# A change to a kernel

A Trainium2 kernel in raw Bass. Each change is traced through the code before it is run; then its result is given, and at the end why.

## The inputs

From the reference program:

~~~python
D_MODEL = 2048
BATCH = 1
SEQ = 256
DEPTH = 2
PLE_DIM = 256
EPS = 1e-6
RW_HEAD_DIM = 64
RW_WIDTH = D_MODEL // 4
RW_HEADS = RW_WIDTH // RW_HEAD_DIM
RW_DECAY_RANK = 32
RW_AAA_RANK = 32
RW_GATE_RANK = 96
RW_LN_EPS = 64e-5
RW_COLS = 3 * RW_WIDTH + RW_DECAY_RANK + RW_AAA_RANK + RW_GATE_RANK
GD_HEAD_DIM = 128
GD_WIDTH = 3 * D_MODEL // 8
GD_HEADS = GD_WIDTH // GD_HEAD_DIM
GD_CONV = 5
GD_CHUNK = 64
GD_COLS = 4 * GD_WIDTH + 4 * GD_HEADS
ML_V_DIM = 128
ML_QK_DIM = 64
ML_WIDTH = D_MODEL - RW_WIDTH - GD_WIDTH
ML_HEADS = ML_WIDTH // ML_V_DIM
ML_CHUNK = 64
ML_GATE_CAP = 15.0
ML_COLS = 2 * ML_HEADS * ML_QK_DIM + 2 * ML_WIDTH + 4 * ML_HEADS
N_IN = RW_COLS + GD_COLS + ML_COLS
D_FF = 11 * D_MODEL // 4
FFN_CONV = 3
kernel_name = "hybrid_rwkv7_gdn_mlstm_encoder"
~~~

The reference program's inputs, by name, type and shape:

~~~text
x: float32 [1, 256, 2048]
p: float32 [2, 1, 256, 256]
norm_mix: float32 [2, 2048]
w_in: float32 [2, 2048, 7120]
rw_shift_mu: float32 [2, 2, 1696]
rw_w0: float32 [2, 2, 512]
rw_w2: float32 [2, 2, 32, 512]
rw_a0: float32 [2, 2, 512]
rw_a2: float32 [2, 2, 32, 512]
rw_g2: float32 [2, 96, 512]
rw_k_k: float32 [2, 512]
rw_k_a: float32 [2, 512]
rw_r_k: float32 [2, 8, 64]
rw_ln_g: float32 [2, 512]
rw_ln_b: float32 [2, 512]
gd_conv_w: float32 [2, 5, 2304]
gd_a_log: float32 [2, 2, 6]
gd_dt_bias: float32 [2, 2, 6]
gd_norm_g: float32 [2, 128]
ml_i_bias: float32 [2, 2, 6]
ml_f_bias: float32 [2, 2, 6]
ml_norm_g: float32 [2, 768]
w_out: float32 [2, 2048, 2048]
norm_ffn: float32 [2, 2048]
w_up: float32 [2, 2048, 11264]
ffn_conv_w: float32 [2, 3, 11264]
ffn_conv_b: float32 [2, 11264]
w_down: float32 [2, 5632, 2048]
norm_ple: float32 [2, 2048]
w_ple_gate: float32 [2, 2048, 2048]
w_ple_proj: float32 [2, 256, 2048]
norm_final: float32 [2048]
~~~

## The kernel

This version passes the check below. Parts that the changes do not touch are left out, as marked.

~~~python
from contextlib import ExitStack
import math
import concourse.bass as bass
# ... lines 4 to 9 stand in the diff
ACT = mybir.ActivationFunctionType
AX_X = mybir.AxisListType.X
P = 128
# ... lines 13 to 16 left out
def trunk(nc, x, p, norm_mix, w_in, rw_shift_mu, rw_w0, rw_w2, rw_a0, rw_a2, rw_g2, rw_k_k, rw_k_a,
# ... lines 18 to 20 left out
    DEPTH, D, N_IN = w_in.shape
    T = x.shape[1]
    NT = T // P
    KT = D // P
    RW = rw_w0.shape[2]
    RC = RW // P
    RD, RG = rw_w2.shape[2], rw_g2.shape[1]
    GH = gd_a_log.shape[2]
    GW = GH * P
    MH = ml_i_bias.shape[2]
    MW = MH * P
    GP, MP = GH // 2, MH // 2
    TAPS, FTAPS = gd_conv_w.shape[1], ffn_conv_w.shape[1]
    FF = w_down.shape[1]
# ... lines 35 to 41 stand in the diff
    MT_C0 = MQ_C0 + MH * P
    GT_W, MT_W = GW + 4 * GH, 2 * MW + 4 * MH
    assert MT_C0 + MT_W == N_IN
    blocks = [("rw", b, RW_C0 + RW * b, [P] * RC) for b in range(3)]
# ... lines 46 to 48 left out
    blocks += [("mlq", b, MQ_C0 + 3 * P * b, [P] * 3) for b in range(MH // 3)]
# ... lines 50 to 65 stand in the diff
                    ("fbias", 2 * FT), ("mu_wa", 2), ("mu_g", 2)):
        rows[name] = NR
# ... lines 68 to 104 stand in the diff
        headones = sb("headones", [P, P])
# ... lines 106 to 109 left out
        pred = [sb(f"pred{d}", [P, 4, P], BF16) for d in range(2)]
# ... lines 111 to 151 stand in the diff
            rw_u rw_uf rw_state rw_s0 rw_pv2 rw_rf2 rw_u2 rw_uf2 rw_y rw_yc rw_var rw_rstd rw_done
            gd_sp gd_ln gd_gl gd_cum gd_cumc gd_exp gd_silu gd_sq gd_ssq gd_rn gd_vt gd_vtc gd_qk gd_kt gd_ktc gd_sc
            gd_gb gd_arg gd_d gd_dm gd_nt gd_rhs gd_u gd_uf gd_state gd_s0 gd_ks gd_rs gd_us gd_usc gd_y gd_yc
# ... lines 155 to 161 stand in the diff
        FIRST = (0, NT - 1)
        LAST_COL = (P - 1, 0)
        LEV = LEVELS - 1
        def bc(ap, n):
            return ap.unsqueeze(2).to_broadcast([ap.shape[0], ap.shape[1], n])
        def bmid(ap, n):
            return ap.unsqueeze(1).to_broadcast([ap.shape[0], n, ap.shape[1]])
        w_in_v = w_in.rearrange("l (k p) n -> l p k n", p=P)
        w_out_v = w_out.rearrange("l (k p) n -> l p k n", p=P)
        w_up_v = w_up.rearrange("l (k p) n -> l p k n", p=P)
        w_down_v = w_down.rearrange("l (k p) n -> l p k n", p=P)
        w_pg_v = w_ple_gate.rearrange("l (k p) n -> l p k n", p=P)
# ... lines 174 to 207 left out
        def ml_diag(d):
            flat = scores[d][:, :, :, :].rearrange("p a b c -> p (a b c)")
# ... lines 210 to 219 stand in the diff
                sp.dma_start(H[:, t, :], x[0, t * P:(t + 1) * P, :]).then_inc(S["h_in"], 16)
# ... lines 221 to 227 stand in the diff
                sp.wait_ge(S["mixp_free"], L + 1)
                for r, tile, p0, k, src in row_pieces():
                    a = src(L)[r:r + k, :]
                    sp.dma_start(prow[p0:p0 + k, tile, 0:a.shape[1]], a).then_inc(S["rows_in"], 16)
                for dst, src in mixer_params(L):
                    sp.dma_start(dst, src).then_inc(S["mixp_in"], 16)
                for i, b in enumerate(blocks):
                    if i == 1:
                        sp.wait_ge(S["ut_ready"], L * 24 + 8)
# ... lines 237 to 255 stand in the diff
                    for k in range(FT // KS):
                        load(SL_DOWN + FT // KS * i + k,
                             w_down_v[L, :, KS * k:KS * k + KS, 512 * i:512 * i + 512], 512, base)
                for i in range(NO):
# ... lines 260 to 267 stand in the diff
                sp.wait_ge(S["fin_out"], t + 1)
                sp.dma_start(out[0, t * P:(t + 1) * P, :], YB[:, t, :]).then_inc(S["out_done"], 16)
            sp.wait_ge(S["out_done"], 16 * NT)
        @block.gpsimd
        def _(pool):
# ... lines 273 to 290 left out
            for m in range(LEVELS):
                b = 1 << m
                for d in range(2):
# ... lines 294 to 296 left out
                    lo, nb = (b, 0)[d], P // (2 * b)
# ... lines 298 to 306 left out
            with pool.Fori(0, DEPTH) as L:
                with pool.Fori(0, GP) as i:
                    n = pool.snap(L * (2 * GP) + i * 2)
                    for d in range(2):
# ... lines 311 to 313 left out
                        pool.tensor_tensor(scores[d][:, 1, :, :], scores[d][:, 1, :, :], bmid(incl[d][:], 4),
                                           ALU.mult).then_inc(S["gd_dm"], 1)
                with pool.Fori(0, MP) as i:
                    n = pool.snap(L * (2 * MP) + i * 2)
                    for d in range(2):
                        pool.wait_ge(S["ml_d"], n + (d + 1))
                        dg = ml_diag(d)
# ... lines 321 to 330 stand in the diff
                return pe.matmul(o_, a, b, start=start, stop=stop, skip_group_check=True)
# ... lines 332 to 360 stand in the diff
                for d in range(2):
# ... lines 362 to 367 left out
                for lv in range(LEV):
# ... lines 369 to 376 left out
                    for d in range(2):
# ... lines 378 to 383 left out
                        for j in range(4):
# ... lines 385 to 391 stand in the diff
                    last = turn(ps[j // 4][:, (j % 4) * P:(j % 4 + 1) * P], prow[:, j, :])
                last.then_inc(S["par_turned"], 1)
# ... lines 394 to 420 stand in the diff
                for j in range(2):
# ... lines 422 to 623 left out
                        last.then_inc(S["ml_num"], 1)
# ... lines 625 to 649 stand in the diff
                pe.wait_ge(S["pin_in"], L * 16 + 16)
# ... lines 651 to 653 left out
                last.then_inc(S["p_turned"], 1)
                pe.wait_ge(S["pt_ready"], L + 1)
                def before(i):
                    if i >= 2:
                        pe.wait_ge(S["ple_done"], L * NO + (i - 1))
                def after(i):
                    if i == 0:
                        pe.wait_ge(S["proj_in"], L * 16 + 16)
                    for t in range(NT):
                        for k in range(PLE // P):
# ... lines 664 to 670 stand in the diff
            def a(o_, i_, f, **kw):
                return act.activation(o_, i_, f, **kw)
            def rms(q):
                act.wait_ge(S["h_ready"], q)
# ... lines 675 to 677 left out
                a(small[:, 2:2 + NT], small[:, 0:NT], ACT.Sqrt, scale=1.0 / D, bias=epsb[:, 0:1]).then_inc(S["rms_ready"], 1)
# ... lines 679 to 682 left out
            def t1(m2):
                for d in range(2):
                    act.wait_ge(S["inv_t1p"], m2 + (d + 1))
                    a(mono(TN[d][:, :, :], 4), ps[4 * d + 1][:, :], ACT.Copy).then_inc(S["inv_tn1"], 1)
                ml = act.snap(m2 * LEV)
                for lv in range(LEV - 1):
# ... lines 689 to 702 stand in the diff
                        elif kind == "lora":
# ... lines 704 to 709 left out
                act.wait_ge(S["blk_evac"], L * NB + 4)
                a(zlora[0:RD, 0, :], zlora[0:RD, 0, :], ACT.Tanh)
                a(zlora[0:RG, 1, :], zlora[0:RG, 1, :], ACT.Sigmoid).then_inc(S["lora_act"], 1)
# ... lines 713 to 724 left out
                with act.Fori(0, RC) as c:
# ... lines 726 to 739 left out
                    for src, dst, k, done in (("rw_u", uf, 0, "rw_uf"), ("rw_pv2", rf, 1, "rw_rf2"), ("rw_u2", uf, 1, "rw_uf2")):
                        for d in range(2):
                            bank = {"rw_u": ps[4 * d][:, 0:P], "rw_pv2": ps[4 * d + 2][:, 0:P], "rw_u2": ps[4 * d][:, P:2 * P]}[src]
# ... lines 743 to 789 left out
                a(zmt[:, :, MW:2 * MW], zmt[:, :, MW:2 * MW], ACT.Sigmoid).then_inc(S["ml_sig"], 1)
                act.wait_ge(S["ml_backc"], L + 1)
                a(gates[:, 2, :, :], gates[:, 1, :, :], ACT.Exp, scale=-1.0).then_inc(S["ml_expm"], 1)
                with act.Fori(0, MP) as i:
                    n = act.snap(L * MP + i)
                    n2 = act.snap(n * 2)
                    for d in range(2):
                        act.wait_ge(S["ml_arg"], n2 + (d + 1))
# ... lines 798 to 810 stand in the diff
                            last = a(up_buf(g)[:, c, :], ps[4 * g + c][:, 0:T], ACT.Identity, scale=par[:, ds(i * 4 + tap, 1)],
                                     bias=par[:, ds(i * 4 + bias, 1)])
                        last.then_inc(S["up_vact" if g else "up_gact"], 1)
# ... lines 814 to 822 stand in the diff
                        last = a(mono(TN[t][:, :, :], 4), ps[4 * (i % 2) + t][:, :], ACT.Sigmoid)
                    last.then_inc(S["ple_sig"], 1)
            rms(3 * DEPTH + 1)
        @block.vector
        def _(v):
            v.wait_ge(S["consts"], 1)
            v.wait_ge(S["h_in"], 16 * NT)
            v.sem_inc(S["h_ready"], 1)
            MUL, ADD, SUB, MAX, MIN = ALU.mult, ALU.add, ALU.subtract, ALU.max, ALU.min
            def norm(q):
                v.wait_ge(S["rms_ready"], q)
                v.reciprocal(small[:, 4:4 + NT], small[:, 2:2 + NT])
# ... lines 835 to 846 stand in the diff
                        off, w = taps[k]
                        lo, hi = max(0, -off), T - max(0, off)
                        last = v.scalar_tensor_tensor(z[:, lo:hi], psum[:, lo + off:hi + off], w, z[:, lo:hi], MUL, ADD)
                    if k < len(groups[0][2]) - 1:
                        v.drain()
# ... lines 852 to 858 stand in the diff
                last.then_inc(S["h_ready"], 1)
            def invert(m2, nt):
                for d in range(2):
                    v.tensor_tensor(TT[d][:, :, :], nt(d), bmid(lev[1 - d][:, 0, :], 4), MUL).then_inc(S["inv_t1"], 1)
# ... lines 863 to 871 left out
            def head_out(i, n, fam, gain, gate, col):
# ... lines 873 to 885 left out
                                           gate(t), MUL)
# ... lines 887 to 892 stand in the diff
                v.drain().then_inc(S["row_free"], 1)
                for dst, m0, m1, k in ((0, rows["mu"], rows["mu"] + 3 * RC, 3 * RC), (3 * RC, rows["mu_wa"], rows["mu_wa"] + 1, 1),
                                       (3 * RC + 1, rows["mu_g"], rows["mu_g"] + 1, 1)):
                    v.tensor_tensor(mu_mid[:, dst:dst + k], par[:, m0:m0 + k], par[:, m1:m1 + k], ADD)
# ... lines 897 to 913 stand in the diff
                        groups = []
                        for c, w in enumerate(tiles):
# ... lines 916 to 924 left out
                                cols = [(-1, m), (1, m + 1)]
# ... lines 926 to 932 stand in the diff
                        else:
                            zt, w = (zgt, GT_W // 2) if kind == "gdt" else (zmt, MT_W // 4)
# ... lines 935 to 940 stand in the diff
                    n = v.snap(L * RC + c)
# ... lines 942 to 950 left out
                    for d in range(2):
# ... lines 952 to 954 left out
                        for t in range(NT):
                            o_, i_ = cs[d][:, t * P:(t + 1) * P], sw[:, t * P:(t + 1) * P]
                            if d:
                                o_, i_ = o_[:, ::-1], i_[:, ::-1]
# ... lines 959 to 1038 left out
                    v.tensor_tensor(YB[:, :, ds(c * P, P)], tt, sgate[:, :, ds(c * P, P)], MUL).then_inc(S["rw_done"], 1)
# ... lines 1040 to 1162 left out
                with v.Fori(0, MP) as i:
# ... lines 1164 to 1208 left out
                    v.tensor_tensor(OL, OL, OT, ADD)
# ... lines 1210 to 1225 stand in the diff
                            taps = [(k - FTAPS // 2, par[:, ds(i * 4 + (rows["fconv"] + k * 2 * FT + FT * g + c), 1)])
# ... lines 1227 to 1244 stand in the diff
                        s_ = mono(TN[t][:, :, :], 4)
# ... lines 1246 to 1250 left out
                    last.then_inc(S["ple_done"], 1)
                v.drain().then_inc(S["h_ready"], 1)
            v.wait_ge(S["rms_ready"], 3 * DEPTH + 1)
# ... lines 1254 to 1256 left out
            for t in range(NT):
                v.scalar_tensor_tensor(YB[:, t, :], H[:, t, :], small[:, 4 + t:5 + t], Z[:, 0:D], MUL, MUL).then_inc(S["fin_out"], 1)
# ... lines 1259 to 1262 left out
def kernel(**inputs):
    import numpy as _np
# ... lines 1265 to 1271 stand in the diff
        arrays[f"in_{name}_dram"] = a
        args.append(nc.dram_tensor(f"in_{name}_dram", a.shape, _mybir.dt.from_np(a.dtype), kind="ExternalInput").ap())
    shape = _np.asarray(inputs["x"]).shape
# ... lines 1275 to 1278 left out
~~~

## The check

Each version is built for the chip and then run in the instruction-level simulator with its race detector on. The run must end, and the outputs must be finite and agree with the reference within bounds. A version can fail by a data race, a semaphore race, a deadlock, NaN or inf, wrong values, a read of memory that it has not written, or a refusal by the build. The simulator fills memory that was never written with NaN and refuses most reads of bytes that still belong to an earlier tile.

## Change 1, to the kernel above

~~~diff
--- before.py
+++ after.py
@@ -4,6 +4,7 @@
 from concourse import mybir
 from concourse.bass import ds
 F32 = mybir.dt.float32
+F32R = mybir.dt.float32r
 BF16 = mybir.dt.bfloat16
 I16 = mybir.dt.int16
 ALU = mybir.AluOpType
@@ -35,7 +36,8 @@
     FT = FF // P
     PLE = p.shape[3]
     assert NT == 2 and rw_a2.shape[2] == RD and 2 * RD <= 64 and GH % 2 == 0 and MH % 2 == 0
-    RING, KS = 4, 4
+    RING, KS = 4, 2
+    KSLOTS = KT // KS
     RW_C0, GQ_C0 = 0, 3 * RW + 2 * RD + RG
     GT_C0 = GQ_C0 + 3 * GW
     MQ_C0 = GT_C0 + GW + 4 * GH
@@ -50,16 +52,21 @@
     blocks += [("mlt", b, MT_C0 + MT_W // 4 * b, None) for b in range(4)]
     NB = len(blocks)
     def width(block):
+        if block[0] == "lora":
+            return 2 * RD + P
         return sum(block[3]) if block[3] else (GT_W // 2 if block[0] == "gdt" else MT_W // 4)
     NO = D // 512
     NU = FT // 4
     SL_IN = 0
-    SL_OUT = SL_IN + 4 * NB
-    SL_UP = SL_OUT + 4 * NO
-    SL_DOWN = SL_UP + 8 * NU
+    SL_OUT = SL_IN + KSLOTS * NB
+    SL_UP = SL_OUT + KSLOTS * NO
+    SL_DOWN = SL_UP + 2 * KSLOTS * NU
     SL_PLE = SL_DOWN + NO * FT // KS
-    SL = SL_PLE + 4 * NO
-    assert SL % RING == 0 and all(s % RING == 0 for s in (SL_OUT, SL_UP, SL_DOWN, SL_PLE))
+    SL = SL_PLE + KSLOTS * NO
+    AHEAD = RING - 1
+    def slot_width(slot):
+        return width(blocks[slot // KSLOTS]) if slot < SL_OUT else 512
+    assert SL % RING == 0 and all(s % RING == 0 for s in (SL_OUT, SL_UP, SL_DOWN, SL_PLE, 2 * KSLOTS))
     rows, NR = {}, 0
     for name, n in (("norm0", KT), ("norm1", KT), ("norm2", KT), ("mu", 6 * RC), ("w0", 2 * RC), ("a0", 2 * RC),
                     ("k_k", RC), ("k_a", RC), ("r_k", RC), ("conv", TAPS * 3 * GH), ("fconv", FTAPS * 2 * FT),
@@ -68,37 +75,32 @@
         NR += n
     PT = -(-NR // P)
     with ExitStack() as ctx:
-        def sb(name, shape, dt=F32):
-            return ctx.enter_context(nc.sbuf_tensor(name, shape, dt))
+        def mono(ap, k=None):
+            return ap.rearrange("p a c -> p (a c)")
         def sem(name):
             return ctx.enter_context(nc.semaphore(name))
+        place = nc.sbuf_base // 32 * 32 + 32
+        def at(name, shape, offset, dt=F32):
+            return nc.alloc_sbuf_tensor_at(name, shape, dt, offset=offset)
+        def sb(name, shape, dt=F32):
+            nonlocal place
+            tensor = at(name, shape, place, dt)
+            place += -(-math.prod(shape[1:]) * (2 if dt == BF16 else 4) // 32) * 32
+            return tensor
         H = sb("H", [P, NT, D])
-        UT = sb("UT", [P, KT, T])
-        YB = sb("YB", [P, NT, D])
         ring = sb("ring", [P, RING, KS, 512])
-        zwords = RC * 3 * T + 2 * T + 3 * GH * T + NT * GT_W + MH * T + NT * MT_W
-        Z = sb("Z", [P, max(zwords, FT * T)])
-        o = 0
-        def zpart(n):
-            nonlocal o
-            o += n
-            return Z[:, o - n:o]
-        zrw = zpart(3 * RC * T).rearrange("p (c t) -> p c t", t=T)
-        zlora = zpart(2 * T).rearrange("p (c t) -> p c t", t=T)
-        zgd = zpart(3 * GH * T).rearrange("p (c t) -> p c t", t=T)
-        zgt = zpart(NT * GT_W).rearrange("p (t c) -> p t c", t=NT)
-        zmq = zpart(MH * T).rearrange("p (c t) -> p c t", t=T)
-        zmt = zpart(NT * MT_W).rearrange("p (t c) -> p t c", t=NT)
-        gT = Z[:, 0:FT * T].rearrange("p (c t) -> p c t", t=T)
-        swa = UT[:, :, :].rearrange("p (k c d) t -> p k d c t", k=2, d=2)
-        u_tmp = YB
-        projw = YB[:, :, :].rearrange("p k n -> p (k n)").rearrange("p (k n) -> p k n", k=PLE // P)
+        whi = sb("whi", [P, RING, KS, 512], F32R)
+        wlo = sb("wlo", [P, RING, KS, 512], F32R)
+        u_place = place
+        uhi = sb("uhi", [P, KT, T], F32R)
+        ulo = sb("ulo", [P, KT, T], F32R)
+        UA = at("UA", [P, KT, T], u_place)
+        swa = UA[:, :, :].rearrange("p (k c d) t -> p k d c t", k=2, d=2)
+        sc1_place = u_place + 4 * KT * T
         par = sb("par", [P, PT * P])
         mu_mid = sb("mu_mid", [P, 3 * RC + 2])
         lnp = sb("lnp", [P, 2, RW])
         gdn = sb("gdn", [P, P])
-        w2sb = YB[0:2 * RD, 0, RW:3 * RW].rearrange("p (d c) -> p d c", d=2)
-        g2sb = YB[0:RG, 1, RW:2 * RW]
         gpar = sb("gpar", [P, 4, 2 * GH])
         ident = sb("ident", [P, P])
         ones = sb("ones", [P, P])
@@ -111,41 +113,63 @@
         one_h = sb("one_h", [P, P], BF16)
         epsb = sb("epsb", [P, 4])
         small = sb("small", [P, 16])
-        sgate = sb("sgate", [P, NT, RW])
-        scores = [sb(f"scores{d}", [P, 4, 4, P]) for d in range(2)]
+        heads = sb("heads", [P, 12, P])
+        OL, OT, Vt = heads[:, 0:4, :], heads[:, 4:8, :], heads[:, 8:12, :]
+        prow = heads[:, 0:PT, :]
+        pin = mono(heads[:, PT:PT + NT * PLE // P, :]).rearrange("p (t c) -> p t c", t=NT)
+        coef = sb("coef", [P, NT, 2])
+        st = sb("st", [P, 4, 4])
+        mid = [sb(f"mid{d}", [P, 4]) for d in range(2)]
+        gates = sb("gates", [P, 6, NT, 2 * GH])
+        gs = sb("gs", [P, 24, 2])
+        gx = sb("gx", [P, 3, NT, 4 * GH])
+        arena = place
+        g_bytes = 4 * FT * T
+        ghi = at("ghi", [P, FT, T], arena, F32R)
+        glo = at("glo", [P, FT, T], arena + g_bytes, F32R)
+        zwords = RC * 3 * T + 2 * T + 3 * GH * T + NT * GT_W + MH * T + NT * MT_W
+        Z = sb("Z", [P, zwords])
+        scores = [sb("scores0", [P, 4, 4, P]), at("scores1", [P, 4, 4, P], sc1_place)]
         TN = [sb(f"TN{d}", [P, 4, P]) for d in range(2)]
         TT = [sb(f"TT{d}", [P, 4, P]) for d in range(2)]
         XS = [sb(f"XS{d}", [P, 4, P]) for d in range(2)]
-        AR = [sb(f"AR{d}", [P, NT, 2, P]) for d in range(2)]
-        KB = [sb(f"KB{d}", [P, 2, T]) for d in range(2)]
-        cs = [sb(f"cs{d}", [P, T]) for d in range(2)]
-        ew = [YB[:, 1, RW + 3 * T * d:RW + 3 * T * (d + 1)].rearrange("p (k t) -> p k t", k=3) for d in range(2)]
-        mid = [sb(f"mid{d}", [P, 4]) for d in range(2)]
-        ch = YB[:, 0, RW:RW + 6 * T].rearrange("p (k t) -> p k t", k=6)
-        chg = UT[:, 0:2, :]
-        ewg = [UT[:, 2 + 2 * j:4 + 2 * j, :] for j in range(2)]
-        mln = UT[:, 6:9, :].rearrange("p k t -> p (k t)")[:, 0:MW]
-        V1 = UT[:, 9:12, :].rearrange("p k t -> p (k t)")[:, 0:NT * 2 * (P + 2)]\
-            .rearrange("p (j h c) -> p j h c", j=NT, h=2)
-        heads = sb("heads", [P, 12, P])
-        OL, OT, Vt = heads[:, 0:4, :], heads[:, 4:8, :], heads[:, 8:12, :]
-        prow = heads[:, 0:PT, :]
+        AR = [at(f"AR{d}", [P, NT, 2, P], sc1_place + 8192 + 2048 * d) for d in range(2)]
+        KB = [at(f"KB{d}", [P, 2, T], sc1_place + 12288 + 2048 * d) for d in range(2)]
         KBt = [sb(f"KBt{d}", [P, 2, P]) for d in range(2)]
         rf = [sb(f"rf{d}", [P, 2, P]) for d in range(2)]
+        cs = [sb(f"cs{d}", [P, T]) for d in range(2)]
+        sgate = sb("sgate", [P, NT, RW])
+        YB = sb("YB", [P, NT, D])
+        assert arena + 2 * g_bytes <= place - 8 * D + 4 * RW
+        projw = YB[:, :, :].rearrange("p k n -> p (k n)").rearrange("p (k n) -> p k n", k=PLE // P)
+        o = 0
+        def zpart(n):
+            nonlocal o
+            o += n
+            return Z[:, o - n:o]
+        zrw = zpart(3 * RC * T).rearrange("p (c t) -> p c t", t=T)
+        zlora = zpart(2 * T).rearrange("p (c t) -> p c t", t=T)
+        zgd = zpart(3 * GH * T).rearrange("p (c t) -> p c t", t=T)
+        zgt = zpart(NT * GT_W).rearrange("p (t c) -> p t c", t=NT)
+        zmq = zpart(MH * T).rearrange("p (c t) -> p c t", t=T)
+        zmt = zpart(NT * MT_W).rearrange("p (t c) -> p t c", t=NT)
+        w2sb = YB[0:2 * RD, 0, RW:3 * RW].rearrange("p (d c) -> p d c", d=2)
+        g2sb = YB[0:RG, 1, RW:2 * RW]
+        ew = [YB[:, 1, RW + 3 * T * d:RW + 3 * T * (d + 1)].rearrange("p (k t) -> p k t", k=3) for d in range(2)]
+        ch = YB[:, 0, RW:RW + 6 * T].rearrange("p (k t) -> p k t", k=6)
+        chg = UA[:, 0:2, :]
+        ewg = [UA[:, 2 + 2 * j:4 + 2 * j, :] for j in range(2)]
+        mln = UA[:, 6:9, :].rearrange("p k t -> p (k t)")[:, 0:MW]
+        V1 = UA[:, 9:12, :].rearrange("p k t -> p (k t)")[:, 0:NT * 2 * (P + 2)]\
+            .rearrange("p (j h c) -> p j h c", j=NT, h=2)
         uf = [XS[d][:, 2:4, :] for d in range(2)]
         S0 = [XS[d][:, 0:2, :] for d in range(2)]
         ufg = [scores[d][:, 0, 2:4, :] for d in range(2)]
         S0g = [scores[d][:, 0, 0:2, :] for d in range(2)]
-        coef = sb("coef", [P, NT, 2])
-        st = sb("st", [P, 4, 4])
-        gates = sb("gates", [P, 6, NT, 2 * GH])
-        gs = sb("gs", [P, 24, 2])
-        gx = sb("gx", [P, 3, NT, 4 * GH])
         pT = XS[0][:, :, :].rearrange("p a c -> p (a c)").rearrange("p (k t) -> p k t", t=T)
-        pin = XS[1][:, :, :].rearrange("p a c -> p (a c)").rearrange("p (t c) -> p t c", t=NT)
         ps = [ctx.enter_context(nc.psum_tensor(f"ps{i}", [P, 512], F32)) for i in range(8)]
         NAMES = """consts h_in rows_in mixp_in pin_in proj_in nf_in row_free mixp_free w2_in mln_in
-            landed0 landed1 landed2 landed3 slot_free par_turned par_ready h_ready rms_ready u_ready ut_psum ut_ready
+            landed0 landed1 landed2 landed3 hi_ready lo_ready slot_done par_turned par_ready h_ready rms_ready u_ready ut_psum ut_hi ut_ready
             blk_scaled blk_evac lora_act lora_psum lora_ready gate_psum gate_ready
             rw_sq rw_ssq rw_rn rw_vt rw_vtc rw_cs rw_exp rw_cf rw_coef rw_coefc rw_ops rw_sc rw_masked rw_pv rw_rf
             inv_t1 inv_t1p inv_tn1 inv_x inv_xs inv_t inv_tn inv_tt
@@ -155,7 +179,7 @@
             gd_ss gd_rstd gd_done
             ml_x ml_tanh ml_f ml_ln ml_g ml_rt ml_rows ml_back ml_backc ml_expm ml_sig ml_in ml_sc ml_mb ml_arg ml_d
             ml_dm ml_p ml_num ml_numc ml_ss ml_rstd ml_done
-            yt_psum yt_ready up_gact up_gconv up_silu up_vact up_done p_turned pt_ready ple_psum ple_sig ple_done
+            yt_psum yt_hi yt_ready up_gact up_gconv up_silu up_vact up_vconv up_done p_turned pt_ready ple_psum ple_sig ple_done
             fin_out out_done""".split()
         S = {n: sem(n) for n in NAMES}
         block = ctx.enter_context(nc.Block())
@@ -210,10 +234,8 @@
             return [flat[:, h * 2 * T:(h + 1) * 2 * T].rearrange("p (u c) -> p u c", c=P)[:, 0:4:3, :] for h in range(2)]
         def third(ap, k):
             return ap.rearrange("p (k c) -> p k c", k=k)
-        def mono(ap, k):
-            return ap.rearrange("p a c -> p (a c)")
         def up_buf(g):
-            return scores[g][:, :, :, :].rearrange("p a b c -> p (a b c)")[:, 0:4 * T].rearrange("p (c t) -> p c t", t=T)
+            return YB[:, 1, 4 * T * g:4 * T * (g + 1)].rearrange("p (c t) -> p c t", t=T)
         @block.sync
         def _(sp):
             for t in range(NT):
@@ -221,7 +243,7 @@
             with sp.Fori(0, DEPTH) as L:
                 base = sp.snap(L * SL)
                 def load(slot, src, w, n):
-                    sp.wait_ge(S["slot_free"], n + (slot + 1))
+                    sp.wait_ge(S["lo_ready"], n + (slot + 1))
                     sp.dma_start(ring[:, slot % RING, :, 0:w], src).then_inc(S[f"landed{slot % RING}"], 16)
                 sp.wait_ge(S["consts"], 1)
                 sp.wait_ge(S["row_free"], L + 1)
@@ -237,19 +259,19 @@
                         sp.dma_start(w2sb[0:RD], rw_w2[L].rearrange("d r c -> r d c")).then_inc(S["w2_in"], 16)
                         sp.dma_start(w2sb[RD:2 * RD], rw_a2[L].rearrange("d r c -> r d c")).then_inc(S["w2_in"], 16)
                         sp.dma_start(g2sb, rw_g2[L]).then_inc(S["w2_in"], 16)
-                    for k in range(4):
-                        load(SL_IN + 4 * i + k, w_in_v[L, :, KS * k:KS * k + KS, b[2]:b[2] + width(b)], width(b), base)
+                    for k in range(KSLOTS):
+                        load(SL_IN + KSLOTS * i + k, w_in_v[L, :, KS * k:KS * k + KS, b[2]:b[2] + width(b)], width(b), base)
                 for i in range(NO):
                     if i == 1:
                         sp.wait_ge(S["rw_done"], L * RC + RC)
                         sp.dma_start(mln, ml_norm_g[L].partition_broadcast(P)).then_inc(S["mln_in"], 16)
-                    for k in range(4):
-                        load(SL_OUT + 4 * i + k, w_out_v[L, :, KS * k:KS * k + KS, 512 * i:512 * i + 512], 512, base)
+                    for k in range(KSLOTS):
+                        load(SL_OUT + KSLOTS * i + k, w_out_v[L, :, KS * k:KS * k + KS, 512 * i:512 * i + 512], 512, base)
                 with sp.Fori(0, NU) as i:
-                    n = sp.snap(base + i * 8)
+                    n = sp.snap(base + i * (2 * KSLOTS))
                     for g in range(2):
-                        for k in range(4):
-                            load(SL_UP + 4 * g + k, w_up_v[L, :, KS * k:KS * k + KS, ds(i * 512 + g * FF, 512)], 512, n)
+                        for k in range(KSLOTS):
+                            load(SL_UP + KSLOTS * g + k, w_up_v[L, :, KS * k:KS * k + KS, ds(i * 512 + g * FF, 512)], 512, n)
                 sp.wait_ge(S["ut_ready"], L * 24 + 16)
                 sp.dma_start(pin, p[L, 0].rearrange("(t q) c -> q t c", q=P)).then_inc(S["pin_in"], 16)
                 for i in range(NO):
@@ -260,8 +282,8 @@
                     if i == 1:
                         sp.wait_ge(S["ut_ready"], L * 24 + 24)
                         sp.dma_start(projw, w_ple_proj[L].rearrange("(k q) n -> q k n", q=P)).then_inc(S["proj_in"], 16)
-                    for k in range(4):
-                        load(SL_PLE + 4 * i + k, w_pg_v[L, :, KS * k:KS * k + KS, 512 * i:512 * i + 512], 512, base)
+                    for k in range(KSLOTS):
+                        load(SL_PLE + KSLOTS * i + k, w_pg_v[L, :, KS * k:KS * k + KS, 512 * i:512 * i + 512], 512, base)
             sp.wait_ge(S["h_ready"], 3 * DEPTH + 1)
             sp.dma_start(Z[:, 0:D], norm_final.partition_broadcast(P)).then_inc(S["nf_in"], 16)
             for t in range(NT):
@@ -321,10 +343,19 @@
                         for h in range(2):
                             pool.tensor_tensor(dg[h], dg[h], bmid(incl[d][:], 2), ALU.mult)
                         pool.drain().then_inc(S["ml_dm"], 1)
+                with pool.Fori(0, NU) as i:
+                    pool.wait_ge(S["up_vconv"], L * NU + (i + 2))
+                    pool.tensor_tensor(up_buf(0), up_buf(0), up_buf(1), ALU.mult)
+                    pool.drain()
+                    pool.tensor_copy(ghi[:, ds(i * 4, 4), :], up_buf(0))
+                    pool.drain()
+                    pool.tensor_tensor(glo[:, ds(i * 4, 4), :], up_buf(0), ghi[:, ds(i * 4, 4), :].bitcast(F32),
+                                       ALU.subtract).then_inc(S["up_done"], 1)
         @block.tensor
         def _(pe):
-            pe.sem_inc(S["slot_free"], RING)
-            for credit in ("row_free", "mixp_free", "up_gconv", "up_done"):
+            pe.sem_inc(S["slot_done"], RING)
+            pe.sem_inc(S["lo_ready"], RING)
+            for credit in ("row_free", "mixp_free", "up_gconv", "up_vconv", "up_done"):
                 pe.sem_inc(S[credit], 1)
             pe.wait_ge(S["consts"], 1)
             def mm(o_, a, b, start, stop):
@@ -332,29 +363,35 @@
             def turn(o_, a):
                 n = a.shape[0]
                 return pe.transpose(o_, a, ident[0:n, 0:n])
-            def slot_wait(landed, slot):
-                pe.wait_ge(S[f"landed{slot % RING}"], landed + 16 * (slot // RING + 1))
+            def slot_wait(base, slot):
+                pe.wait_ge(S["lo_ready"], base + (RING + slot + 1))
+            def product(o_, a, b, first, last):
+                mm(o_, a[0], b[0], first, False)
+                mm(o_, a[0], b[1], False, False)
+                return mm(o_, a[1], b[0], False, last)
+            def wparts(slot, kk, lo, n):
+                return tuple(w[:, slot % RING, kk, lo:lo + n] for w in (whi, wlo))
             def turn_rows(src, psum_sem):
-                for t in range(NT):
-                    if psum_sem == "ut_psum":
-                        pe.wait_ge(S["u_ready"], uq + (t + 1))
-                    for g in range(4):
+                for g in range(4):
+                    for t in range(NT):
+                        if psum_sem == "ut_psum" and g == 0:
+                            pe.wait_ge(S["u_ready"], uq + (t + 1))
                         for c in range(4):
-                            last = turn(ps[4 * t + g][:, c * P:(c + 1) * P], src[:, t, (4 * g + c) * P:(4 * g + c + 1) * P])
+                            last = turn(ps[2 * g + t][:, c * P:(c + 1) * P], src[:, t, (4 * g + c) * P:(4 * g + c + 1) * P])
                         last.then_inc(S[psum_sem], 1)
-            def token_product(lhs, slot0, landed, kt, bank_of, before=None, after=None):
+            def token_product(hi, lo, slot0, base, kt, bank_of, before=None, after=None):
                 for i in range(NO):
                     if before:
                         before(i)
                     for k in range(kt // KS):
                         slot = slot0 + kt // KS * i + k
-                        slot_wait(landed, slot)
+                        slot_wait(base, slot)
                         for t in range(NT):
                             for kk in range(KS):
                                 c = KS * k + kk
-                                last = mm(ps[bank_of(i, t)][:, :], lhs[:, c, t * P:(t + 1) * P], ring[:, slot % RING, kk, :],
-                                          c == 0, c == kt - 1)
-                        last.then_inc(S["slot_free"], 1)
+                                last = product(ps[bank_of(i, t)][:, :], (hi[:, c, t * P:(t + 1) * P], lo[:, c, t * P:(t + 1) * P]),
+                                               wparts(slot, kk, 0, 512), c == 0, c == kt - 1)
+                        last.then_inc(S["slot_done"], 1)
                     if after:
                         after(i)
             def invert(m2, nt):
@@ -385,7 +422,7 @@
                             last = mm(ps[4 * d + 2][:, j * P:(j + 1) * P], XS[d][:, j, :], TT[d][:, j, :], True, True)
                         last.then_inc(S["inv_t"], 1)
             with pe.Fori(0, DEPTH) as L:
-                landed = pe.snap(L * (16 * SL // RING))
+                base = pe.snap(L * SL)
                 pe.wait_ge(S["h_ready"], L * 3 + 1)
                 pe.wait_ge(S["rows_in"], L * ROWS_TOTAL + ROWS_TOTAL)
                 for j in range(PT):
@@ -394,27 +431,29 @@
                 pe.wait_ge(S["par_ready"], L + 1)
                 uq = pe.snap(L * 6)
                 turn_rows(YB, "ut_psum")
-                pe.wait_ge(S["ut_ready"], L * 24 + 8)
                 nb = pe.snap(L * NB)
                 for i, (kind, b, c0, tiles) in enumerate(blocks):
                     if i >= 2:
                         pe.wait_ge(S["blk_evac"], nb + (i - 1))
                     g = 4 * (i % 2)
-                    for k in range(4):
-                        slot = SL_IN + 4 * i + k
-                        slot_wait(landed, slot)
-                        off = 0
-                        for c, w in enumerate(tiles or ()):
+                    for k in range(KSLOTS):
+                        slot = SL_IN + KSLOTS * i + k
+                        if i == 0 and k % 2 == 0:
+                            pe.wait_ge(S["ut_ready"], L * 24 + max(4, k + 2))
+                        slot_wait(base, slot)
+                        for c in range(len(tiles or ())):
+                            off = 2 * RD * c if kind == "lora" else P * c
                             for kk in range(KS):
-                                last = mm(ps[g + c][0:w, 0:T], ring[:, slot % RING, kk, off:off + w], UT[:, KS * k + kk, :],
-                                          k == kk == 0, k == kk == 3)
-                            off += w
+                                u = KS * k + kk
+                                last = product(ps[g + c][:, 0:T], wparts(slot, kk, off, P), (uhi[:, u, :], ulo[:, u, :]),
+                                               u == 0, u == KT - 1)
                         for t in range(0 if tiles else NT):
                             w = width((kind, b, c0, tiles))
                             for kk in range(KS):
-                                last = mm(ps[g + t][:, 0:w], UT[:, KS * k + kk, t * P:(t + 1) * P],
-                                          ring[:, slot % RING, kk, 0:w], k == kk == 0, k == kk == 3)
-                        last.then_inc(S["slot_free"], 1)
+                                u = KS * k + kk
+                                last = product(ps[g + t][:, 0:w], (uhi[:, u, t * P:(t + 1) * P], ulo[:, u, t * P:(t + 1) * P]),
+                                               wparts(slot, kk, 0, w), u == 0, u == KT - 1)
+                        last.then_inc(S["slot_done"], 1)
                 pe.wait_ge(S["lora_act"], L + 1)
                 pe.wait_ge(S["w2_in"], L * 48 + 48)
                 pe.wait_ge(S["blk_evac"], nb + NB)
@@ -625,25 +664,26 @@
                 pe.wait_ge(S["ml_done"], L * MP + MP)
                 turn_rows(YB, "yt_psum")
                 pe.wait_ge(S["yt_ready"], L * 8 + 8)
-                token_product(UT, SL_OUT, landed, KT, lambda i, t: 2 * i + t)
+                token_product(uhi, ulo, SL_OUT, base, KT, lambda i, t: 2 * i + t)
                 uq = pe.snap(L * 6 + 2)
                 turn_rows(YB, "ut_psum")
                 with pe.Fori(0, NU) as i:
                     pe.wait_ge(S["ut_ready"], L * 24 + 16)
                     n = pe.snap(L * NU + i)
-                    la = pe.snap(landed + i * (16 * 8 // RING))
+                    la = pe.snap(base + i * (2 * KSLOTS))
                     for g in range(2):
-                        pe.wait_ge(S["up_done" if g else "up_gconv"], n + 1)
-                        for k in range(4):
-                            slot = SL_UP + 4 * g + k
+                        pe.wait_ge(S["up_vconv" if g else "up_gconv"], n + 1)
+                        for k in range(KSLOTS):
+                            slot = SL_UP + KSLOTS * g + k
                             slot_wait(la, slot)
                             for c in range(4):
                                 for kk in range(KS):
-                                    last = mm(ps[4 * g + c][:, 0:T], ring[:, slot % RING, kk, c * P:(c + 1) * P],
-                                              UT[:, KS * k + kk, :], k == kk == 0, k == kk == 3)
-                            last.then_inc(S["slot_free"], 1)
+                                    u = KS * k + kk
+                                    last = product(ps[4 * g + c][:, 0:T], wparts(slot, kk, c * P, P),
+                                                   (uhi[:, u, :], ulo[:, u, :]), u == 0, u == KT - 1)
+                            last.then_inc(S["slot_done"], 1)
                 pe.wait_ge(S["up_done"], L * NU + (NU + 1))
-                token_product(gT, SL_DOWN, landed, FT, lambda i, t: 2 * i + t)
+                token_product(ghi, glo, SL_DOWN, base, FT, lambda i, t: 2 * i + t)
                 uq = pe.snap(L * 6 + 4)
                 turn_rows(YB, "ut_psum")
                 pe.wait_ge(S["ut_ready"], L * 24 + 24)
@@ -664,7 +704,7 @@
                             last = mm(ps[4 * (i % 2) + 2 + t][:, :], pT[:, k, t * P:(t + 1) * P],
                                       projw[:, k, 512 * i:512 * i + 512], k == 0, k == PLE // P - 1)
                     last.then_inc(S["ple_psum"], 1)
-                token_product(UT, SL_PLE, landed, KT, lambda i, t: 4 * (i % 2) + t, before, after)
+                token_product(uhi, ulo, SL_PLE, base, KT, lambda i, t: 4 * (i % 2) + t, before, after)
         @block.scalar
         def _(act):
             act.wait_ge(S["consts"], 1)
@@ -689,14 +729,37 @@
                     for d in range(2):
                         act.wait_ge(S["inv_t"], ml + (2 * lv + d + 1))
                         a(mono(TN[d][:, :, :], 4), ps[4 * d + 1][:, :], ACT.Copy).then_inc(S["inv_tn"], 1)
+            def split_hi(base, landed, first, end):
+                for slot in range(first, min(end, SL)):
+                    w = slot_width(slot)
+                    act.wait_ge(S[f"landed{slot % RING}"], landed + 16 * (slot // RING + 1))
+                    act.wait_ge(S["slot_done"], base + (slot + 1))
+                    a(whi[:, slot % RING, :, 0:w], ring[:, slot % RING, :, 0:w], ACT.Copy).then_inc(S["hi_ready"], 1)
+            def turned_hi(psum_sem, hi_sem, q8, row=None):
+                for g in range(4):
+                    for t in range(NT):
+                        act.wait_ge(S[psum_sem], q8 + (2 * g + t + 1))
+                        bank = third(ps[2 * g + t][:, :], 4)
+                        if row is None:
+                            last = a(uhi[:, 4 * g:4 * g + 4, t * P:(t + 1) * P], bank, ACT.Copy)
+                        for c in range(4 if row is not None else 0):
+                            k = 4 * g + c
+                            last = a(uhi[:, k, t * P:(t + 1) * P], bank[:, c, :], ACT.Copy, scale=par[:, row + k:row + k + 1])
+                        last.then_inc(S[hi_sem], 1)
             with act.Fori(0, DEPTH) as L:
+                sl = act.snap(L * SL)
+                la = act.snap(L * (16 * SL // RING))
+                split_hi(sl, la, 0, AHEAD)
                 rms(L * 3 + 1)
                 NSC = sum(b[0] in ("rw", "lora", "gdq") for b in blocks)
                 act.wait_ge(S["par_ready"], L + 1)
+                turned_hi("ut_psum", "ut_hi", act.snap(L * 24), rows["norm0"])
                 for i, (kind, b, c0, tiles) in enumerate(blocks):
+                    end = SL_IN + KSLOTS * (i + 1)
+                    split_hi(sl, la, end - KSLOTS + AHEAD, end + AHEAD)
                     if kind not in ("rw", "lora", "gdq"):
                         continue
-                    act.wait_ge(S["slot_free"], L * SL + (RING + SL_IN + 4 * i + 4))
+                    act.wait_ge(S["slot_done"], sl + (RING + end))
                     for c, w in enumerate(tiles):
                         if kind == "rw":
                             sc, dst = mu_mid[:, RC * b + c:RC * b + c + 1], zrw[:, RC * b + c, :]
@@ -798,13 +861,20 @@
                         a(ml_flat(d), ml_flat(d), ACT.Exp, scale=-1.0).then_inc(S["ml_d"], 1)
                     act.wait_ge(S["ml_ss"], n + 1)
                     rsqrt(st[:, 2, :], st[:, 1, :], 1.0 / P, epsb[:, 0:1]).then_inc(S["ml_rstd"], 1)
+                turned_hi("yt_psum", "yt_hi", act.snap(L * 8))
+                split_hi(sl, la, SL_OUT + AHEAD, SL_UP + AHEAD)
                 rms(L * 3 + 2)
+                turned_hi("ut_psum", "ut_hi", act.snap(L * 24 + 8), rows["norm1"])
                 with act.Fori(0, NU) as i:
                     n = act.snap(L * NU + i)
-                    sl = act.snap(L * SL + i * 8)
-                    act.wait_ge(S["up_done"], n + 1)
+                    sli = act.snap(L * SL + i * (2 * KSLOTS))
+                    lai = act.snap(L * (16 * SL // RING) + i * (16 * 2 * KSLOTS // RING))
                     for g in range(2):
-                        act.wait_ge(S["slot_free"], sl + (RING + SL_UP + 4 * g + 4))
+                        end = SL_UP + KSLOTS * (g + 1)
+                        split_hi(sli, lai, end - KSLOTS + AHEAD, end + AHEAD)
+                        if g == 0:
+                            act.wait_ge(S["up_done"], n + 1)
+                        act.wait_ge(S["slot_done"], sli + (RING + end))
                         for c in range(4):
                             tap = rows["fconv"] + FTAPS // 2 * 2 * FT + FT * g + c
                             bias = rows["fbias"] + FT * g + c
@@ -814,9 +884,13 @@
                         if g == 0:
                             act.wait_ge(S["up_gconv"], n + 2)
                             a(up_buf(0), up_buf(0), ACT.Silu).then_inc(S["up_silu"], 1)
+                split_hi(sl, la, SL_DOWN + AHEAD, SL_PLE + AHEAD)
                 rms(L * 3 + 3)
+                turned_hi("ut_psum", "ut_hi", act.snap(L * 24 + 16), rows["norm2"])
                 for i in range(NO):
-                    act.wait_ge(S["slot_free"], L * SL + (RING + SL_PLE + 4 * i + 4))
+                    end = SL_PLE + KSLOTS * (i + 1)
+                    split_hi(sl, la, end - KSLOTS + AHEAD, end + AHEAD)
+                    act.wait_ge(S["slot_done"], sl + (RING + end))
                     if i:
                         act.wait_ge(S["ple_done"], L * NO + i)
                     for t in range(NT):
@@ -835,12 +909,25 @@
                 v.drain()
                 for t in range(NT):
                     v.tensor_scalar(YB[:, t, :], H[:, t, :], small[:, 4 + t:5 + t], None, MUL).then_inc(S["u_ready"], 1)
-            def norm_turned(q8, row):
-                for t in range(NT):
-                    for g in range(4):
-                        v.wait_ge(S["ut_psum"], q8 + (4 * t + g + 1))
-                        v.tensor_tensor(UT[:, 4 * g:4 * g + 4, t * P:(t + 1) * P], third(ps[4 * t + g][:, :], 4),
-                                        bc(par[:, row + 4 * g:row + 4 * g + 4], P), MUL).then_inc(S["ut_ready"], 1)
+            def split_lo(base, first, end):
+                for slot in range(first, min(end, SL)):
+                    w = slot_width(slot)
+                    v.wait_ge(S["hi_ready"], base + (slot + 1))
+                    v.tensor_tensor(wlo[:, slot % RING, :, 0:w], ring[:, slot % RING, :, 0:w],
+                                    whi[:, slot % RING, :, 0:w].bitcast(F32), SUB).then_inc(S["lo_ready"], 1)
+            def turned_lo(hi_sem, ready_sem, q8, row=None):
+                for g in range(4):
+                    for t in range(NT):
+                        v.wait_ge(S[hi_sem], q8 + (2 * g + t + 1))
+                        bank = third(ps[2 * g + t][:, :], 4)
+                        if row is None:
+                            last = v.tensor_tensor(ulo[:, 4 * g:4 * g + 4, t * P:(t + 1) * P], bank,
+                                                   uhi[:, 4 * g:4 * g + 4, t * P:(t + 1) * P].bitcast(F32), SUB)
+                        for c in range(4 if row is not None else 0):
+                            k = 4 * g + c
+                            last = v.scalar_tensor_tensor(ulo[:, k, t * P:(t + 1) * P], bank[:, c, :], par[:, row + k:row + k + 1],
+                                                          uhi[:, k, t * P:(t + 1) * P].bitcast(F32), MUL, SUB)
+                        last.then_inc(S[ready_sem], 1)
             def add_taps(groups):
                 for k in range(len(groups[0][2])):
                     for psum, z, taps in groups:
@@ -852,7 +939,9 @@
                 return last
             def residual(slot0, kt, sl):
                 for i in range(NO):
-                    v.wait_ge(S["slot_free"], sl + (RING + slot0 + kt // KS * (i + 1)))
+                    end = slot0 + kt // KS * (i + 1)
+                    split_lo(sl, end - kt // KS + AHEAD, end + AHEAD)
+                    v.wait_ge(S["slot_done"], sl + (RING + end))
                     for t in range(NT):
                         hh = H[:, t, 512 * i:512 * i + 512]
                         last = v.tensor_tensor(hh, hh, ps[2 * i + t][:, :], ADD)
@@ -887,6 +976,7 @@
                 last.then_inc(S[fam + "_done"], 1)
             with v.Fori(0, DEPTH) as L:
                 sl = v.snap(L * SL)
+                split_lo(sl, 0, AHEAD)
                 v.wait_ge(S["par_turned"], L + 1)
                 v.tensor_copy(par[:, 0:4 * P], ps[0][:, :])
                 v.tensor_copy(par[:, 4 * P:PT * P], ps[1][:, 0:(PT - 4) * P])
@@ -897,17 +987,13 @@
                 v.drain()
                 v.tensor_scalar(mu_mid[:, :], mu_mid[:, :], -1.0, 1.0, MUL, ADD).then_inc(S["par_ready"], 1)
                 norm(L * 3 + 1)
-                norm_turned(L * 24, rows["norm0"])
-                for d in range(2):
-                    v.memset(scores[d][:, :, :, :], 0.0)
-                v.drain()
-                for d in range(2):
-                    v.tensor_copy(scores[d][:, :, 2, :], bmid(ident[:, :], 4))
-                v.drain()
+                turned_lo("ut_hi", "ut_ready", v.snap(L * 24), rows["norm0"])
                 nsc = 0
                 NSC = sum(b[0] in ("rw", "lora", "gdq") for b in blocks)
                 for i, (kind, b, c0, tiles) in enumerate(blocks):
                     g = 4 * (i % 2)
+                    end = SL_IN + KSLOTS * (i + 1)
+                    split_lo(sl, end - KSLOTS + AHEAD, end + AHEAD)
                     if kind in ("rw", "lora", "gdq"):
                         nsc += 1
                         v.wait_ge(S["blk_scaled"], L * NSC + nsc)
@@ -926,7 +1012,7 @@
                             groups.append((ps[g + c][0:w, :], z, [(o_, par[0:w, m:m + 1]) for o_, m in cols]))
                         last = add_taps(groups)
                     else:
-                        v.wait_ge(S["slot_free"], sl + (RING + SL_IN + 4 * i + 4))
+                        v.wait_ge(S["slot_done"], sl + (RING + end))
                         if kind == "mlq":
                             for c in range(3):
                                 last = v.tensor_copy(zmq[:, 3 * b + c, :], ps[g + c][:, 0:T])
@@ -935,6 +1021,12 @@
                             for t in range(NT):
                                 last = v.tensor_copy(zt[:, t, w * b:w * b + w], ps[g + t][:, 0:w])
                     last.then_inc(S["blk_evac"], 1)
+                for d in range(2):
+                    v.memset(scores[d][:, :, :, :], 0.0)
+                v.drain()
+                for d in range(2):
+                    v.tensor_copy(scores[d][:, :, 2, :], bmid(ident[:, :], 4))
+                v.drain()
                 with v.Fori(0, RC) as c:
                     v.wait_ge(S["gate_ready"], L + 1)
                     v.wait_ge(S["mixp_in"], L * MIXP_TOTAL + MIXP_TOTAL)
@@ -1210,16 +1302,18 @@
                     head_out(i, n, "ml", lambda h: bmid(mln[:, ds(i * T + h * P, P)], 2),
                              lambda t: zmt[:, t, ds(i * T + MW, T)].rearrange("p (h c) -> p h c", h=2), RW + GW)
                 v.drain().then_inc(S["mixp_free"], 1)
-                for j in range(8):
-                    t, g = j // 4, j % 4
-                    v.wait_ge(S["yt_psum"], L * 8 + (j + 1))
-                    v.tensor_copy(UT[:, 4 * g:4 * g + 4, t * P:(t + 1) * P], third(ps[j][:, :], 4)).then_inc(S["yt_ready"], 1)
+                turned_lo("yt_hi", "yt_ready", v.snap(L * 8))
                 residual(SL_OUT, KT, sl)
                 norm(L * 3 + 2)
-                norm_turned(L * 24 + 8, rows["norm1"])
+                turned_lo("ut_hi", "ut_ready", v.snap(L * 24 + 8), rows["norm1"])
                 with v.Fori(0, NU) as i:
                     n = v.snap(L * NU + i)
+                    sli = v.snap(L * SL + i * (2 * KSLOTS))
                     for g in range(2):
+                        end = SL_UP + KSLOTS * (g + 1)
+                        split_lo(sli, end - KSLOTS + AHEAD, end + AHEAD)
+                        if g == 1:
+                            v.wait_ge(S["up_silu"], n + 1)
                         v.wait_ge(S["up_vact" if g else "up_gact"], n + 1)
                         groups = []
                         for c in range(4):
@@ -1227,18 +1321,16 @@
                                     for k in range(FTAPS) if k != FTAPS // 2]
                             groups.append((ps[4 * g + c], up_buf(g)[:, c, :], taps))
                         last = add_taps(groups)
-                        if g == 0:
-                            last.then_inc(S["up_gconv"], 1)
-                    v.drain()
-                    v.wait_ge(S["up_silu"], n + 1)
-                    v.tensor_tensor(gT[:, ds(i * 4, 4), :], up_buf(0), up_buf(1), MUL).then_inc(S["up_done"], 1)
+                        last.then_inc(S["up_vconv" if g else "up_gconv"], 1)
                 residual(SL_DOWN, FT, sl)
                 norm(L * 3 + 3)
-                norm_turned(L * 24 + 16, rows["norm2"])
+                turned_lo("ut_hi", "ut_ready", v.snap(L * 24 + 16), rows["norm2"])
                 v.wait_ge(S["p_turned"], L + 1)
                 v.tensor_copy(pT[:, :, :].rearrange("p k t -> p (k t)"), ps[7][:, :])
                 v.drain().then_inc(S["pt_ready"], 1)
                 for i in range(NO):
+                    end = SL_PLE + KSLOTS * (i + 1)
+                    split_lo(sl, end - KSLOTS + AHEAD, end + AHEAD)
                     v.wait_ge(S["ple_sig"], L * NO + (i + 1))
                     v.wait_ge(S["ple_psum"], L * NO + (i + 1))
                     for t in range(NT):
@@ -1265,7 +1357,7 @@
     import concourse.bacc as _bacc
     from concourse import mybir as _mybir
     from concourse.bass_utils import run_bass_kernel_spmd as _run
-    nc = _bacc.Bacc("TRN2", target_bir_lowering=False, num_devices=1)
+    nc = _bacc.Bacc("TRN2", target_bir_lowering=False, num_devices=1, dynamic_dma_scratch_size=256)
     arrays, args = {}, []
     for name in _INS:
         a = _np.ascontiguousarray(inputs[name])
~~~

### Trace

1. Hunks in order.
- Imports: adds `F32R`.
- Constants: `KS` 4 to 2, `KSLOTS = KT // KS` = 8, `AHEAD` = 3, `slot_width`; the lora block is widened to 192 columns.
- Allocation: explicit addresses. `whi`/`wlo`/`uhi`/`ulo` are new. `UA` lies over `uhi`; `scores1`, `AR`, `KB` lie over `ulo`; `ghi`/`glo` lie over `Z` and scratch up to part of `YB`; `pin` moves into `heads`.
- Semaphores: `slot_free` becomes `hi_ready`, `lo_ready`, `slot_done`; `ut_hi`, `yt_hi`, `up_vconv` are added.
- Helpers: `up_buf` moves to `YB` row 1.
- Sync: `load` waits `lo_ready`; loops run over `KSLOTS`.
- Pool: gated product and its split.
- Tensor: three-term `product`, new bank order in `turn_rows`, new waits.
- Scalar: `split_hi`, `turned_hi`.
- Vector: `split_lo`, `turned_lo`, later memset of `scores`, reworked up loop.
- Builder: DMA scratch becomes 256.

2. Overlay sizes. `uhi` takes 16*256*4 = 16384 bytes, so `sc1_place` is the start of `ulo`. `scores1` fills 0..8191, `AR` 8192..12287, `KB` 12288..16383, an exact fit. `Z` has 3072+512+4608+1584+1536+3120 = 14432 words, 57728 bytes. Adding scores0 8192, TN/TT/XS 12288, KBt+rf 4096, cs 2048 and sgate 4096 puts `YB` at 88448. `ghi` and `glo` end at 90112, inside `YB` row 0, columns 0..415. `up_buf` is in row 1, so they do not meet. `YB` is next written after the down product is consumed, through `slot_done` in `residual`.

3. SBUF total. The printed tensors come to about 222144 bytes against 229376. Four allocation lines and `sbuf_base` are not visible, so the total cannot be formed.

4. `pin`. `NR` = 546 gives `PT` = 5; `pin` takes heads 5..8. It is loaded after `ut_ready` L*24+16, when the mixer is finished with `heads`. `prow` uses heads 0..4. No overlap.

5. Is a matmul into banks 0..3 issued while they are being read? `turn_rows` uses bank 2g+t. Block 0 first waits `ut_ready` >= 4, so groups 0 and 1 (banks 0..3) have been read by both engines. k=4 waits 6 and needs columns 8,9 of group 2; k=6 waits 8. Block 1, in banks 4..7, follows 8. The Vector read of a bank follows the Scalar read through `ut_hi`, which is what the Trainium skill's PSUM page asks for by bank and quadrant.

6. Ring protocol. `lo_ready` and `slot_done` start at 4. Loading slot s waits `lo_ready` >= s+1, so slot s-4 has been split. `split_hi` of s waits `slot_done` >= s+1, so s-4 has been consumed. PE waits `lo_ready` >= 4+s+1. PE's credit precedes every Vector increment, because the first load itself needs it. Data ordering is sound.

7. Block loop. At block 0 (end=8), both engines split slots 3..10. Slots 8..10 need SP past `ut_ready` 8, which `turned_lo` has already given. At a middle block with end=e, slot e+2 needs `slot_done` >= e+3, so e-1 slots consumed; PE in that block only needs the evacuation two blocks back, already done. The last block has end=`SL_OUT`, so the split covers `SL_OUT-5` to `SL_OUT+2`.

8. What is `lo_ready` after the block loop? In layer 0, slots 0..SL_OUT+2 are split, SL_OUT+3 increments plus the credit 4: `lo_ready` = SL_OUT+7. The next split on the Vector engine is in `residual(SL_OUT, KT, sl)`, whose first range starts at end-8+3 = SL_OUT+3. On Scalar it is `split_hi(sl, la, SL_OUT + AHEAD, SL_UP + AHEAD)`, placed after `turned_hi("yt_psum", ...)`. Both come after the whole mixer.

9. Does SP need more than that during the mixer? Its loop is `for i in range(NO)`, with `if i == 1:` issuing the `mln` DMA, then `for k in range(KSLOTS)`. So i=0 issues loads SL_OUT+0..SL_OUT+7 before the `mln` DMA. Load SL_OUT+6 waits `lo_ready` >= SL_OUT+7: met. Load SL_OUT+7 waits `lo_ready` >= SL_OUT+8: the value is SL_OUT+7. SP stops there.
In the earlier version i=0 held four loads, exactly the four ring slots freed by the input projection, so SP reached the `mln` DMA unaided.

10. Can anything raise it? The split of SL_OUT+3 needs Scalar past `turned_hi("yt_psum")`. That needs PE's `turn_rows(YB, "yt_psum")`, behind `pe.wait_ge(S["ml_done"], L * MP + MP)`. `ml_done` comes from `head_out(i, n, "ml", lambda h: bmid(mln[...]` on Vector, which reads `mln`. The wait on `mln_in` is not printed, but the semaphore is retained in `NAMES`, the passing code must order that read after the DMA, and this wait cannot lie after the `ml` loop. So Vector waits `mln_in`, `mln_in` waits SP, SP waits `lo_ready`, and that waits Vector's own later code: a cycle. The printed structure points to the wait.

11. Do the other mid-stream DMAs share this? `w2_in` is issued after input loads 0..7. Load 7 needs the split of slot 3, which block 0 performs without w2; it closes. `projw` follows PLE loads 0..7. Load SL_PLE+7 needs the split of SL_PLE+3, done at i=0 of the PLE loops before any wait on `ple_psum`; PE only waits `proj_in` after consuming the i=0 slots. That also progresses.

12. Up loop. Pool waits `up_vconv` >= n+2, the credit plus n+1 increments. Vector's g=1 waits `up_silu`, so the Silu is covered transitively. Scalar waits `up_done` >= n+1 before rewriting `up_buf(0)`. At i=0 the credits satisfy the waits; at i=10 the splits reach SL_DOWN+2, and the next calls start at SL_DOWN+3. No cycle here.

13. Late memset of `scores`. It runs after Vector has waited for the last block's `slot_done`, so PE has finished with `ulo`. Scalar Copy with a per-partition scale and an F32R output is a builder matter; the Trainium skill says table functions take scale pointers and does not say more about this form.

14. Weighing. The cycle in steps 8 to 10 is arithmetic, off by one slot, and holds on every schedule in layer 0. The remaining doubts (space, operand forms) are only possible and have no line behind them. The forecast is a hang in the mLSTM stage of the first layer, with SP held on `lo_ready` for slot SL_OUT+7 and Vector waiting for `mln`.

Verdict before the run: it deadlocks (chance of passing: 4 in 100).

### Result

The version deadlocked.

~~~text
DeadlockException: Deadlock detected!
simulate(): machine quiescent with 40 timeline(s) still parked — deadlock:
  core 0 I-10741: parked on SemWait { wait: SyncWait { sync_type: semaphore, id: 218, ant_name: Some("ml_arg"), wait_mode: sem_ge_reg, wait_value: None, wait_reg: Some("Activation_tmp_10738") }, receive_overhead_ns: 8 }
  core 0 I-14830: parked on SemWait { wait: SyncWait { sync_type: semaphore, id: 116, ant_name: Some("lo_ready"), wait_mode: sem_ge_reg, wait_value: None, wait_reg: Some("SP_tmp_1437") }, receive_overhead_ns: 0 }
  core 0 I-15052: parked on SemWait { wait: SyncWait { sync_type: semaphore, id: 110, ant_name: Some("mln_in"), wait_mode: sem_ge_reg, wait_value: None, wait_reg: Some("DVE_tmp_13456") }, receive_overhead_ns: 11 }
  core 0 I-2834: parked on SemWait { wait: SyncWait { sync_type: semaphore, id: 219, ant_name: Some("ml_d"), wait_mode: sem_ge_reg, wait_value: None, wait_reg: Some("Pool_tmp_2831") }, receive_overhead_ns: 35 }
  core 0 I-6595: parked on SemWait { wait: SyncWait { sync_type: semaphore, id: 215, ant_name: Some("ml_in"), wait_mode: sem_ge_reg, wait_value: None, wait_reg: Some("PE_tmp_6592") }, receive_overhead_ns: 29 }
[cut]
~~~

## Trying a fix

Steps 8 to 10 found it: SP is parked on `lo_ready`, DVE on `mln_in`; PE (`ml_in`), Activation (`ml_arg`) and Pool (`ml_d`) wait behind them. The `mln` DMA must follow load SL_OUT+2, precede SL_OUT+7, and still wait `rw_done`; `k == RING` does this.

~~~diff
--- before.py
+++ after.py
@@ -263,8 +263,8 @@
                         load(SL_IN + KSLOTS * i + k, w_in_v[L, :, KS * k:KS * k + KS, b[2]:b[2] + width(b)], width(b), base)
                 for i in range(NO):
-                    if i == 1:
-                        sp.wait_ge(S["rw_done"], L * RC + RC)
-                        sp.dma_start(mln, ml_norm_g[L].partition_broadcast(P)).then_inc(S["mln_in"], 16)
                     for k in range(KSLOTS):
+                        if i == 0 and k == RING:
+                            sp.wait_ge(S["rw_done"], L * RC + RC)
+                            sp.dma_start(mln, ml_norm_g[L].partition_broadcast(P)).then_inc(S["mln_in"], 16)
                         load(SL_OUT + KSLOTS * i + k, w_out_v[L, :, KS * k:KS * k + KS, 512 * i:512 * i + 512], 512, base)
                 with sp.Fori(0, NU) as i:
~~~

Loads SL_OUT to SL_OUT+3 need at most SL_OUT+4 of the SL_OUT+7 available, so the early splits are fed and SP reaches `rw_done`. That semaphore does not depend on later loads. Guarded by it, `mln` still lands only after `swa` is finished. The remaining risk is a fault the hang hid: the later split-product stages, the Pool product and the large overlays have not yet run. Their printed counts close, so a pass is likelier than not. Chance of passing: 76 in 100.

The patched version passed the check.

The pass confirms the cycle is gone and that nothing it hid fails this check; the patched version was not run on a chip. The patch cures the fault, and `mln` still waits for `rw_done`. Loads SL_OUT+4 to SL_OUT+6, which `lo_ready` already admits, now wait for `rw_done` too. That PE, Activation and Pool wait behind DVE rests partly on left-out lines. The try's words that the large overlays had not yet run are too wide: they hold for `ghi` and `glo`, but Activation was parked on `ml_arg`, past its `RC` loop, so the RWKV stage had already used `scores1`, which lies over `ulo`.

## Why change 1 failed

The rule comes from the queue's program order: a DMA that releases a consumer may not stand behind a load whose `lo_ready` count is raised only after that consumer. Before the change, `KS` of 4 put four loads ahead of `mln`, and the four ring slots that the input projection freed covered them. A chip would hang too (not run): the wait can never be met, and the Trainium skill lists unsatisfiable semaphore waits as a usual cause of hangs.

The trace in hindsight. Steps 8 to 10 decided it. Recounted and matching: 14432 words and 57728 bytes for `Z`, `YB` at 88448 and the end of `ghi`/`glo` at 90112, both counted from `arena`, and `NR` = 546.

Step 10 rested on a left-out wait, which the message then showed. Step 3 could not form the total, and step 13 left the operand form open. The patched version keeps the same allocation and the same Scalar copies, so the build accepts both. The closures in steps 11 and 12 also fit its pass.

To carry over. When a change alters how many ring loads precede another DMA in one queue, or which count admits them, recount the last load's semaphore threshold against the increments available before that DMA's consumer, and check the lower bound as well: loads needed by earlier work must still come first.
